# A change to a kernel

A Trainium2 kernel in Tile for eight cores. Each change is traced through the code before it is run; then its result is given, and at the end why.

## The inputs

From the reference program:

~~~python
D_MODEL = 1024
BATCH = 1
SEQ = 512
DEPTH = 1
RET_HEADS = 8
RET_DK = 64
RET_DV = 128
DN_HEADS = 8
DN_DK = 128
DN_DV = 128
CHUNK = 128
SHORT_CONV = 4
FFN_CONV = 3
D_FF = 2816
ROPE_BASE = 10000.0
EPS = 1e-6
GN_EPS = 1e-5
RET_QK = RET_HEADS * RET_DK
RET_V = RET_HEADS * RET_DV
DN_QK = DN_HEADS * DN_DK
DN_V = DN_HEADS * DN_DV
SPLITS = (RET_QK, RET_QK, RET_V, RET_V, DN_QK, DN_QK, DN_V, DN_V, DN_HEADS, DN_HEADS, D_MODEL, D_MODEL)
D_IN = sum(SPLITS)
DN_CONV_CH = 2 * DN_QK + DN_V
kernel_name = "retention_gated_deltanet_convffn_hybrid"
_drawn_inputs = setup_float32
def setup_float32(seed: int = 0) -> dict:
    key = jax.random.key(0)
    ks = jax.random.split(key, 20)
    f32 = jnp.float32
    nrm = lambda k, shape, s: jax.random.normal(k, shape, f32) * s
    dt = jnp.exp(jax.random.uniform(ks[6], (DEPTH, DN_HEADS), f32, np.log(1e-3), np.log(1e-1)))
    return {
        "x": jax.random.normal(ks[0], (BATCH, SEQ, D_MODEL), f32),
        "g_mix": 1.0 + nrm(ks[1], (DEPTH, D_MODEL), 0.05),
        "w_in": nrm(ks[2], (DEPTH, D_MODEL, D_IN), D_MODEL ** -0.5),
        "ret_norm_g": 1.0 + nrm(ks[3], (DEPTH, RET_V), 0.05),
        "dn_conv_w": nrm(ks[4], (DEPTH, SHORT_CONV, DN_CONV_CH), SHORT_CONV ** -0.5),
        "dn_a_log": jnp.log(jax.random.uniform(ks[5], (DEPTH, DN_HEADS), f32, 1.0, 16.0)),
        "dn_dt_bias": dt + jnp.log(-jnp.expm1(-dt)),
        "dn_norm_g": 1.0 + nrm(ks[7], (DEPTH, DN_DV), 0.05),
        "w_ret_br": nrm(ks[8], (DEPTH, RET_V, D_MODEL), RET_V ** -0.5),
        "w_dn_br": nrm(ks[9], (DEPTH, DN_V, D_MODEL), DN_V ** -0.5),
        "w_o": nrm(ks[10], (DEPTH, D_MODEL, D_MODEL), D_MODEL ** -0.5),
        "g_ffn": 1.0 + nrm(ks[11], (DEPTH, D_MODEL), 0.05),
        "w_up": nrm(ks[12], (DEPTH, D_MODEL, 2 * D_FF), D_MODEL ** -0.5),
        "ffn_conv_w": nrm(ks[13], (DEPTH, FFN_CONV, 2 * D_FF), FFN_CONV ** -0.5),
        "ffn_conv_b": nrm(ks[14], (DEPTH, 2 * D_FF), 0.01),
        "w_down": nrm(ks[15], (DEPTH, D_FF, D_MODEL), D_FF ** -0.5),
        "g_final": 1.0 + nrm(ks[16], (D_MODEL,), 0.05),
    }
def setup_float32(seed=0):
    import zlib
    import numpy as np
    out = dict(_drawn_inputs(seed))
    spreads = {}
    factors = {'ret_norm_g': 3.634, 'dn_norm_g': 3.374, 'ffn_conv_b': 8.0}
    for name, (base, spread) in spreads.items():
        noise = np.random.default_rng([zlib.crc32(name.encode()), seed]).standard_normal(out[name].shape)
        drawn = base * np.exp(spread * noise) if base else spread * noise
        out[name] = __import__('jax').numpy.asarray(drawn.astype(out[name].dtype))
    for name, factor in factors.items():
        out[name] = (out[name] * factor).astype(out[name].dtype)
    return out
def setup_inputs():
    return {k: jnp.asarray(v).astype(jnp.bfloat16) for k, v in setup_float32(0).items()}
~~~

## The kernel

This version passes the check below. Parts that the changes do not touch are left out, as marked.

~~~python
import numpy as np
import ml_dtypes
import concourse.bass as bass
from concourse import mybir
BF = mybir.dt.bfloat16
F32 = mybir.dt.float32
ACTF = mybir.ActivationFunctionType
ALU = mybir.AluOpType
NPB = ml_dtypes.bfloat16
T = 512
D = 1024
C = 128
NCH = 4
EPS = 1e-6
GN_EPS = 1e-5
FF = 2816
FFC = FF // 8
FTILES = [(0, 128), (128, 128), (256, 96)]
GROUPS = [list(range(8))]
def input_shard_spec():
    return {"w_down": (None, ("core_a", "core_b", "hbm"), None)}
def _consts():
    i = np.arange(128)
    ident = np.eye(128)
    sel = np.zeros((128, 4, 64))
    j = np.arange(64)
    for half in range(2):
        sel[64 * half + j, 2 * half, j] = 1.0
        sel[64 * half + j, 2 * half + 1, (j + 32) % 64] = 1.0
    sel = sel.reshape(128, 256)
    tri = (i[None, :] >= i[:, None]).astype(np.float64)
    tri_after = (i[None, :] < i[:, None]).astype(np.float64)
    up_incl = np.where(i[None, :] >= i[:, None], 0.0, -1e30)
    up_strict = np.where(i[None, :] > i[:, None], 0.0, -1e30)
    lo_strict_pos = -up_strict.T
    def blk(s):
        return i // s
    bd = (blk(16)[:, None] == blk(16)[None, :]).astype(np.float64)
    offs = []
    for s in (16, 32, 64):
        same = blk(2 * s)[:, None] == blk(2 * s)[None, :]
        offs.append((same & (blk(s)[:, None] < blk(s)[None, :])).astype(np.float64))
    cb = np.concatenate([ident, np.ones((128, 128)), tri, tri_after, up_incl, up_strict, lo_strict_pos, bd, *offs, sel], axis=1)
    return cb.astype(np.float32).astype(NPB)
def _head_tables():
    i = np.arange(128, dtype=np.float64)
    t = np.arange(T, dtype=np.float64)
    inv = 10000.0 ** (-np.arange(0, 64, 2, dtype=np.float64) / 64)
    ang = t[None, :] * inv[:, None]
    cos = np.concatenate([np.cos(ang), np.cos(ang)], axis=0)
    sin = np.concatenate([np.sin(ang), -np.sin(ang)], axis=0)
    tabs = []
    for h in range(8):
        lg = np.log(1.0 - 2.0 ** (-5.0 - h))
        xi = np.exp(lg * (t % 128 + 1.0))[None, :]
        c2 = np.concatenate([cos * xi, cos * 64.0 ** -0.5], axis=0)
        s2 = np.concatenate([sin * xi, sin * 64.0 ** -0.5], axis=0)
        dm = np.where(i[None, :] >= i[:, None], np.exp(-lg * (i[:, None] + 1.0)), 0.0)
        zeta = np.exp(lg * (127.0 - i))[:, None]
        cd = np.full((128, 1), np.exp(lg * 128))
        tabs.append(np.concatenate([c2, s2, dm, zeta, cd], axis=1))
    return np.stack(tabs).reshape(8 * 128, -1).astype(np.float32)
HT_W = 512 * 2 + 128 + 2
def kernel(tc, ins, outs):
    nc = tc.nc
    V, S, P, PE, SY = nc.vector, nc.scalar, nc.gpsimd, nc.tensor, nc.sync
    pid = SY.partition_id()
    pid_g = P.partition_id()
    x = ins["x"][0]
    w_in = ins["w_in"][0]
    cb_d = nc.inline_tensor(_consts(), name="cbt")
    ht_d = nc.inline_tensor(_head_tables(), name="htt")
    out = outs[0][0]
    with tc.sbuf_pool(name="sb", bufs=1) as sb, tc.psum_pool(name="ps", bufs=5) as psp, tc.psum_pool(name="psf", bufs=3) as psf, tc.manual_schedule(engines={mybir.EngineType.PE, mybir.EngineType.Activation}):
        def ps(name, shape=(128, 512), dt=F32):
            return psp.tile(list(shape), dt, name=name, tag="ps")
        def pf_(name, shape=(128, 512), dt=F32):
            return psf.tile(list(shape), dt, name=name, tag="psf")
        def t_(name, shape, dt=BF, tag=None):
            return sb.tile(list(shape), dt, name=name, tag=tag or name)
        xs = t_("xs", [128, 4, D])
        wt = {}
        for n in ("dk", "dq", "dv", "rqk", "rv", "rg", "dz", "gr", "gd"):
            wt[n] = t_("w_" + n, [128, 8, 128])
        wba = t_("wba", [128, 8, 2])
        cb = t_("cb", [128, 13 * 128])
# ... lines 87 to 98 left out
        def win(off, width):
            return w_in[:, bass.ds(pid * width + off, width)].rearrange("(k p) c -> p k c", p=128)
        xr = x.rearrange("(t p) d -> p t d", p=128)
        S.preload_act_table_set("natural_log_exp_and_others")
        S.dma_start(out=rowG[:], in_=ins["g_mix"][0].rearrange("(k p) -> k p", p=128))
        S.dma_start(out=cb[:, 0:256], in_=cb_d[:, 0:256])
        for t in range(4):
            SY.dma_start(out=xs[:, t, :], in_=xr[:, t, :])
        P.dma_start(out=rowC[:], in_=ins["dn_conv_w"][0].rearrange("k (j h c) -> k j h c", j=3, h=8)[:, :, bass.ds(pid_g, 1), :])
        P.dma_start(out=sc2[:, 0:1], in_=ins["dn_a_log"][0:1, bass.ds(pid_g, 1)].broadcast_to([128, 1]))
        P.dma_start(out=sc2[:, 1:2], in_=ins["dn_dt_bias"][0:1, bass.ds(pid_g, 1)].broadcast_to([128, 1]))
        SY.dma_start(out=cb[:, 256:], in_=cb_d[:, 256:])
        SY.dma_start(out=wba[:, :, 0:1], in_=w_in[:, bass.ds(pid + 7176, 1)].rearrange("(k p) c -> p k c", p=128))
        SY.dma_start(out=wba[:, :, 1:2], in_=w_in[:, bass.ds(pid + 7168, 1)].rearrange("(k p) c -> p k c", p=128))
        SY.dma_start(out=wt["dk"][:], in_=win(4096, 128))
        SY.dma_start(out=wt["dq"][:], in_=win(3072, 128))
        SY.dma_start(out=wt["dv"][:], in_=win(5120, 128))
        P.dma_start(out=rowB[0:1, :], in_=ins["ret_norm_g"][0:1, bass.ds(pid_g * 128, 128)])
        P.dma_start(out=rowB[1:2, :], in_=ins["dn_norm_g"][0:1, :])
        P.dma_start(out=rowB[2:10, :], in_=ins["g_ffn"][0].rearrange("(k p) -> k p", p=128))
        P.dma_start(out=rowB[10:18, :], in_=ins["g_final"].rearrange("(k p) -> k p", p=128))
# ... lines 120 to 131 left out
        for hf in range(2):
# ... lines 133 to 139 left out
        ident, onesb, tri, tri_after, mUi, mUs, mLs, mBD, mO0, mO1, mO2, _s0, _s1 = (cb[:, 128 * n:128 * n + 128] for n in range(13))
# ... lines 141 to 143 left out
        for e in (EPS, EPS * 128.0, GN_EPS):
            epst[e] = t_(f"eps{len(epst)}", [128, 1], F32)
            V.memset(epst[e][:], e)
        def rsq(dst, src, tmp, scale, eps):
            S.activation(tmp, src, ACTF.Ln, scale=scale, bias=epst[eps][0:tmp.shape[0]])
            S.activation(dst, tmp, ACTF.Exp, scale=-0.5)
        def load_lnexp():
            S.preload_act_table_set("natural_log_exp_and_others")
        def load_silu():
            S.preload_act_table_set("silu_and_others")
        def b4(m):
            return m.unsqueeze(1).broadcast_to([128, 4, 128])
        def c4(tl):
            return tl.rearrange("p (c i) -> p c i", c=4)
# ... lines 158 to 162 left out
        r_d = t_("r_d", [128, 8, 64])
        def a2a(cc, dst, src, k):
            inc = cc.remote_dma_broadcast_einops(dst, src, remote_sem=cc.sems[k], rearrange="R p S f -> S p R f")
            cc.wait_inc(cc.sems[k], inc, acquire=[dst])
        with tc.collective(replica_groups=GROUPS, shared_outs=[r_g[0][:], r_g[1][:], r_r[:], r_d[:]], sems=4) as cc:
            uT = t_("uT", [128, 8, T])
# ... lines 169 to 175 left out
            def warm(n):
                p = pf_("warm")
                for _ in range(n):
                    PE.matmul(p[:], wz[:, 0:128], wz[:], start=True, stop=True)
            warm(9)
            def sumsq(t):
                jk = sb.tile([128, D], BF, name="jk", tag=f"jk{t % 2}")
                if t % 2 == 0:
                    S.activation(jk[:], xs[:, t, :], ACTF.Square, accum_out=ss[t][:])
                else:
                    V.scalar_tensor_tensor(jk[:], xs[:, t, :], 1.0, xs[:, t, :], ALU.mult, ALU.mult, accum_out=ss[t][:])
            def xnorm(t):
                rsq(rs[t][:], ss[t][:], rs[t][:], 1.0 / D, EPS)
                V.tensor_scalar(xn[:, t, :], xs[:, t, :], rs[t][:], None, ALU.mult)
# ... lines 190 to 200 left out
            for h in range(2):
# ... lines 202 to 208 left out
                for pt, k0, k1, act_ in pts:
                    for k in range(k0, k1):
# ... lines 211 to 213 left out
                        else:
                            V.tensor_scalar(dst, pt[:, k - k0, :], parG[:, k:k + 1], None, ALU.mult)
            def projT(w, name, pool=ps):
                p = pool(name)
                for k in range(8):
                    PE.matmul(p[:], w(k), uT[:, k, :], start=(k == 0), stop=(k == 7))
                return p
            pzz = pf_("pzz", [128, 2, 4])
            def zz(c):
                for k in range(8):
                    PE.matmul(pzz[:, :, c], uT[:, k, c * 128:(c + 1) * 128], wba[:, k, :], start=(k == 0), stop=(k == 7))
# ... lines 225 to 235 left out
            xp = {}
            def conv_in(n, p, copy):
                xp[n] = t_("xp_" + n, [128, 3 + T])
                P.memset(xp[n][:, 0:3], 0.0)
                copy(xp[n][:, 3:], p[:])
# ... lines 241 to 262 left out
            V.tensor_copy(hl[:, 0], gl[:])
            V.tensor_tensor(hl[:, 1], gl[:], hl[:, 0], ALU.subtract)
            V.tensor_scalar(nhl[:], hl[:], -1.0, None, ALU.mult)
            y = {}
            def cs(c):
                return slice(c * 128, (c + 1) * 128)
            def g_conv(n, pool=ps):
                pcv = pool("pcv")
                for k in range(4):
                    PE.matmul(pcv[:], dgs[n, k][:], xp[n][:, k:k + T], start=(k == 0), stop=(k == 3))
                    yield .263
                y[n] = t_("y_" + n, [128, T])
                if n != "dv":
                    S.activation(y[n][:], pcv[:], ACTF.Silu)
                else:
                    xp["pcv"] = pcv
            def run(g):
                for _ in g:
                    pass
            conv_in("dq", p_dq, V.tensor_copy)
            load_silu()
            run(g_conv("dk"))
            run(g_conv("dq"))
            load_lnexp()
            def rowc(p, s, w, c, rhs, **kw):
                PE.matmul(p[:, cs(c)], hl[:, s, w, c:c + 1].broadcast_to([128, 128]), rhs, **kw)
            pc = pf_("pc", [128, 5, 4])
            for s in range(2):
                PE.matmul(pc[:, 4, :], tri, nhl[:, s, 0, :], start=(s == 0), stop=(s == 1))
            for s in range(2):
                PE.matmul(pc[:, 0, :], tri_after, hl[:, s, 0, :], start=(s == 0), stop=(s == 1))
            for s in range(2):
                PE.matmul(pc[:, 1, :], tri, hl[:, s, 0, :], start=(s == 0), stop=False)
                PE.matmul(pc[:, 1, :], ident, hl[:, s, 1, :], start=False, stop=(s == 1))
            for s in range(2):
                PE.matmul(pc[:, 2, :], ident, hl[:, s, 1, :], start=(s == 0), stop=(s == 1))
            for s in range(2):
                PE.matmul(pc[:, 3, :], onesb, hl[:, s, 0, :], start=(s == 0), stop=(s == 1))
            pcs = t_("pcs", [128, 5, 4], F32)
            V.tensor_copy(pcs[:], pc[:])
            def decay(p, dst, mask):
                for c in range(4):
                    V.scalar_tensor_tensor(dst[:, cs(c)], p[:, cs(c)], pcs[:, 4, c:c + 1], mask, ALU.add, ALU.add)
                S.activation(dst[:], dst[:], ACTF.Exp)
            pGb = pf_("pGb")
            for c in range(4):
                for s in range(2):
                    rowc(pGb, s, 1, c, ident, start=(s == 0), stop=False)
                    rowc(pGb, s, 0, c, tri, start=False, stop=(s == 1))
            ones_q = t_("ones_q", [128, 128])
            P.memset(ones_q[:], 128.0)
            def l2_sum(n, ones):
                sq = t_("sq_" + n, [128, T], tag="sq" + n)
                V.tensor_tensor(sq[:], y[n][:], y[n][:], ALU.mult)
                p = ps("pl2")
                PE.matmul(p[:], ones, sq[:], start=True, stop=True)
                return p
            def l2_fin(n, p, eps):
                e = t_("e_" + n, [128, T], F32, tag={"dk": "jk1", "dq": "jk0"}[n])
                r = t_("r_" + n, [128, T])
                rsq(r[:], p[:], e[:], 1.0, eps)
                V.tensor_tensor(y[n][:], y[n][:], r[:], ALU.mult)
                return y[n]
            pk = l2_sum("dk", onesb)
            pq = l2_sum("dq", ones_q[:])
            p_dv = projT(lambda k: wt["dv"][:, k, :], "pj")
            kT = l2_fin("dk", pk, EPS)
            LTb = t_("LTb", [128, T], F32)
            decay(pGb, LTb, mUs)
            qT = l2_fin("dq", pq, EPS * 128.0)
            cols = t_("cols", [128, 4, 4], F32)
            S.activation(cols[:], pcs[:, 0:4, :], ACTF.Exp)
            conv_in("dv", p_dv, S.copy)
            def tp4(src, pool=ps):
                p = pool("ptp", [128, 4, 128], BF)
                for c in range(4):
                    PE.transpose(p[:, c, :], src[:, c * 128:(c + 1) * 128], ident)
                return p
            def bc(col):
                return col.unsqueeze(2).broadcast_to([128, 4, 128])
            R = {}
            parB = t_("parB", [128, 18], F32)
            def g_mm(p, w):
                for k in range(8):
                    PE.matmul(p[:], wt[w][:, k, :], uT[:, k, :], start=(k == 0), stop=(k == 7))
                    yield .263
            def f_par():
                pp = pf_("ppB", [128, 18], BF)
                PE.transpose(pp[:], rowB[:], ident[0:18, 0:18])
                V.tensor_copy(parB[:], pp[:])
                yield .1
            def f_rqk():
                p = pf_("prq")
                yield from g_mm(p, "rqk")
                R["tc"] = t_("tc", [128, T])
                R["ts"] = t_("ts", [128, T])
                V.tensor_tensor(R["tc"][:], p[:], ht[:, 0:512], ALU.mult)
                V.tensor_tensor(R["ts"][:], p[:], ht[:, 512:1024], ALU.mult)
            def f_rot(n, h, eng):
                p = pf_("prot", [64, T])
                PE.matmul(p[:], sel[:, 2 * h, :], R["tc"][:], start=True, stop=False)
                yield .263
                PE.matmul(p[:], sel[:, 2 * h + 1, :], R["ts"][:], start=False, stop=True)
                yield .263
                R[n] = t_(n, [64, T])
                eng(R[n][:], p[:])
            def f_decay():
                p = pf_("pG")
                for c in range(4):
                    for s in range(2):
                        rowc(p, s, 0, c, tri, start=(s == 0), stop=(s == 1))
                    yield .13
                R["eG"] = t_("eG", [128, T], F32)
                S.activation(R["eG"][:], p[:], ACTF.Exp)
                R["LT"] = t_("LT", [128, T], F32)
                decay(p, R["LT"], mUi)
            def f_rv():
                p = pf_("prv", [128, 4, 128])
                for t in range(4):
                    for k in range(8):
                        PE.matmul(p[:, t, :], uT[:, k, t * 128:(t + 1) * 128], wt["rv"][:, k, :], start=(k == 0), stop=(k == 7))
                        yield .066
                mu = t_("mu", [128, 4], F32)
                V.reduce_sum(mu[:], p[:], axis=mybir.AxisListType.X)
                V.tensor_scalar(mu[:], mu[:], 1.0 / 128, None, ALU.mult)
                R["rv"] = t_("rv", [128, 4, 128])
                V.tensor_tensor(R["rv"][:], p[:], bc(mu[:]), ALU.subtract)
            def f_kz():
                p = pf_("pkz", [128, 4, 64], BF)
                for c in range(4):
                    PE.transpose(p[:, c, :], R["rk"][:, cs(c)], ident[0:64, 0:64])
                    yield .06
                R["kz"] = t_("kz", [128, 4, 64])
                S.activation(R["kz"][:], p[:], ACTF.Copy, scale=ht[:, 1152:1153])
            def f_sc():
                p = pf_("psc")
                for c in range(4):
                    PE.matmul(p[:, cs(c)], R["rk"][:, cs(c)], R["rq"][:, cs(c)], start=True, stop=True)
                    yield .066
                R["sc"] = t_("sc", [128, T])
                V.tensor_tensor(c4(R["sc"][:]), c4(p[:]), b4(ht[:, 1024:1152]), ALU.mult)
            def f_st():
                p = pf_("pSr", [64, 3, 128])
                Sr = [None]
                for c in range(3):
                    PE.matmul(p[:, c, :], R["kz"][:, c, :], R["rv"][:, c, :], start=True, stop=True)
                    yield .066
                for c in range(3):
                    s = t_(f"Sr{c}", [64, 128])
                    if c == 0:
                        V.tensor_copy(s[:], p[:, 0, :])
                    else:
                        V.scalar_tensor_tensor(s[:], Sr[c][:], ht[0:64, 1153:1154], p[:, c, :], ALU.mult, ALU.add)
                    Sr.append(s)
                R["Sr"] = Sr
            def f_pr():
                p = pf_("pr")
                for c in range(4):
                    PE.matmul(p[:, cs(c)], R["rv"][:, c, :], R["sc"][:, cs(c)], start=True, stop=(c == 0))
                    if c:
                        PE.matmul(p[:, cs(c)], R["Sr"][c][:], R["rq"][:, cs(c)], start=False, stop=True)
                    yield .13
                R["pr"] = p
            def f_gate(n, g):
                p = pf_("pz")
                yield from g_mm(p, n)
                R[n] = t_("zs_" + n, [128, T])
                S.activation(R[n][:], p[:], ACTF.Silu)
            def finish(p, zg, g, eps, dst, name, pool):
                sq = t_("fsq_" + name, [128, T], tag={"r": "sqdk", "d": "sqdq"}[name])
                S.activation(sq[:], p[:], ACTF.Square)
                pn = pool("pn")
                PE.matmul(pn[:], onesb, sq[:], start=True, stop=True)
                yield .263
                r = t_("fr_" + name, [128, T], F32, tag={"r": "w_dk", "d": "w_dq"}[name])
                m = t_("fm_" + name, [128, T])
                V.scalar_tensor_tensor(m[:], p[:], parB[:, g:g + 1], zg[:], ALU.mult, ALU.mult)
                rsq(r[:], pn[:], r[:], 1.0 / 128, eps)
                V.tensor_tensor(dst, m[:], r[:], ALU.mult)
            def f_ret():
                yield from finish(R["pr"], R["rg"], 0, GN_EPS, s_r[:].rearrange("p s i -> p (s i)"), "r", pf_)
                a2a(cc, r_r[:], s_r[:], 1)
            def f_gr():
                p = pf_("pgr")
                yield from g_mm(p, "gr")
                S.activation(s_g[0][:], p[:].rearrange("p (s i) -> p s i", s=8), ACTF.Tanh, scale=0.5)
                a2a(cc, r_g[0][:], s_g[0][:], 0)
            def f_gd():
                p = pf_("pgd")
                yield from g_mm(p, "gd")
                V.tensor_copy(s_g[1][:], p[:].rearrange("p (s i) -> p s i", s=8))
                a2a(cc, r_g[1][:], s_g[1][:], 3)
            def f_do(f):
                f()
                yield 0.0
            def f_dvs():
                S.activation(y["dv"][:], xp["pcv"][:], ACTF.Silu)
                yield 0.0
            fills = [f_par(), f_rqk(), f_rv(), f_rot("rq", 0, S.copy), f_rot("rk", 1, S.copy), f_decay(), f_kz(), g_conv("dv", pf_), f_sc(), f_do(load_silu), f_dvs(), f_st(), f_gate("dz", 1), f_gate("rg", 0), f_pr(), f_gr(),
                     f_do(load_lnexp), f_ret(), f_gd()]
            debt = [0.0]
            def F(budget):
                debt[0] += budget
                while fills and debt[0] > 0:
                    try:
                        debt[0] -= next(fills[0])
                    except StopIteration:
                        fills.pop(0)
            pg = ps("pg")
            for c in range(4):
                PE.matmul(pg[:, cs(c)], kT[:, cs(c)], kT[:, cs(c)], start=True, stop=True)
            AT = t_("AT", [128, T])
            Ad = t_("Ad", [128, T])
            AdT = t_("AdT", [128, T])
            V.tensor_tensor(AT[:], pg[:], LTb[:], ALU.mult)
            V.tensor_tensor(c4(AdT[:]), c4(AT[:]), b4(mBD), ALU.mult)
            F(1.0)
            pad = tp4(AdT)
            S.copy(c4(Ad[:]), pad[:])
            X1 = t_("X1", [128, T])
            V.tensor_tensor(c4(X1[:]), b4(ident), c4(AdT[:]), ALU.subtract)
            AO = []
            for l in range(3):
                a = t_(f"AO{l}", [128, T])
                P.tensor_tensor(c4(a[:]), c4(AT[:]), b4(mOff[l]), ALU.mult)
                AO.append(a)
            F(0.8)
            evn = [0]
            def ev(dst, p):
                evn[0] += 1
                if evn[0] % 2:
                    V.tensor_copy(dst, p)
                else:
                    S.copy(dst, p)
            def mm4(l, r):
                p = ps("ms")
                for c in range(4):
                    PE.matmul(p[:, cs(c)], l[:, cs(c)], r[:, cs(c)], start=True, stop=True)
                return p
            pairs = {}
            def out_tile(name):
                key = name[1:].rstrip("T") if name[0] != "A" else name.rstrip("T")
                tag = {"A2": "w_dk", "A4": "w_dq", "2": "w_dv", "4": "jk0", "8": "jk1"}.get(key)
                if tag:
                    if key not in pairs:
                        pairs[key] = t_("pair" + key, [128, 2, T], tag=tag)
                    return pairs[key][:, int(name[0] == "X" or name[-1] == "T"), :]
                return t_(name, [128, T])[:]
            def mmc(name, l, r, add=None, eng=None):
                p = mm4(l, r)
                o = out_tile(name)
                if add is None:
                    (eng or S.copy)(o, p[:])
                else:
                    V.tensor_tensor(o, p[:], add, ALU.add)
                return o
            T1 = t_("T1", [128, T])
            V.tensor_tensor(c4(T1[:]), b4(ident), c4(Ad[:]), ALU.subtract)
            X1, T1 = X1[:], T1[:]
            A2 = mmc("A2", AdT, Ad)
            A2T = mmc("A2T", Ad, AdT, eng=V.tensor_copy)
            F(1.2)
            A4 = mmc("A4", A2T, A2)
            X2 = mmc("X2", A2, X1, X1)
            A4T = mmc("A4T", A2, A2T)
            T2 = mmc("T2", X1, A2, T1)
            F(1.2)
            kn = tp4(kT)
            vk = t_("vk", [128, 4, 256])
            kdec = t_("kdec", [128, 4, 128])
            X4 = mmc("X4", A4, X2, X2)
            A8 = mmc("A8", A4T, A4)
            T4 = mmc("T4", X2, A4, T2)
            F(1.2)
            V.tensor_tensor(vk[:, :, 128:256], kn[:], bc(cols[:, 1, :]), ALU.mult)
            V.tensor_tensor(kdec[:], kn[:], bc(cols[:, 0, :]), ALU.mult)
            Tm = mmc("T8", X4, A8, T4)
            Xm = mmc("X8", A8, X4, X4)
            F(1.2)
            for l in range(3):
                p = mm4(AO[l], Tm)
                W = t_(f"W{l}", [128, T], tag=("xp_dk", "xp_dq", "W2")[l])
                V.tensor_tensor(c4(W[:]), b4(ident), c4(p[:]), ALU.subtract)
                F(1.2)
                if l < 2:
                    Tm2 = mmc(f"Tm{l}", Xm, W)
                    Xn = mmc(f"Xm{l}", W, Xm, eng=V.tensor_copy if l < 2 else None)
                    Tm = Tm2
                else:
                    Xn = mmc(f"Xm{l}", W, Xm, eng=V.tensor_copy if l < 2 else None)
                if l == 1:
                    pa = ps("pa")
                    for c in range(4):
                        PE.matmul(pa[:, cs(c)], kT[:, cs(c)], qT[:, cs(c)], start=True, stop=True)
                    at = t_("at", [128, T])
                    V.tensor_tensor(at[:], pa[:], R["LT"][:], ALU.mult)
                    qd = t_("qd", [128, T])
                    V.tensor_tensor(qd[:], qT[:], R["eG"][:], ALU.mult)
                    vn = tp4(y["dv"])
                    V.tensor_tensor(vk[:, :, 0:128], vn[:], bc(cols[:, 2, :]), ALU.mult)
                F(1.2)
                Xm = Xn
            uw = t_("uw", [128, 4, 256])
            for c2 in range(2):
                p = ps("puw", [128, 2, 256])
                for cc_ in range(2):
                    c = 2 * c2 + cc_
                    PE.matmul(p[:, cc_, :], Xm[:, cs(c)], vk[:, c, :], start=True, stop=True)
                (S.copy, V.tensor_copy)[c2](uw[:, 2 * c2:2 * c2 + 2, :], p[:])
            F(0.5)
            pM = ps("pM")
            pQ = ps("pQ")
            for c in range(1, 3):
                PE.matmul(pM[:, cs(c)], uw[:, c, 128:256], kdec[:, c, :], start=True, stop=True)
            for c in range(1, 4):
                PE.matmul(pQ[:, cs(c)], uw[:, c, 128:256], at[:, cs(c)], start=True, stop=True)
            QW = t_("QW", [128, T])
            MT = t_("MT", [128, 3, 128])
            for c in range(1, 3):
                V.scalar_tensor_tensor(MT[:, c, :], ident, cols[:, 3, c:c + 1], pM[:, cs(c)], ALU.mult, ALU.subtract)
            F(0.3)
            St = [None]
            for c in range(3):
                p = ps("pS", [128, 128])
                PE.matmul(p[:], kdec[:, c, :], uw[:, c, 0:128], start=True, stop=(c == 0))
                if c:
                    PE.matmul(p[:], MT[:, c, :], St[c][:], start=False, stop=True)
                s = t_(f"St{c}", [128, 128])
                S.copy(s[:], p[:])
                St.append(s)
                if c == 0:
                    V.tensor_tensor(QW[:, 128:], qd[:, 128:], pQ[:, 128:], ALU.subtract)
            po = ps("po")
            for c in range(4):
                PE.matmul(po[:, cs(c)], uw[:, c, 0:128], at[:, cs(c)], start=True, stop=(c == 0))
                if c:
                    PE.matmul(po[:, cs(c)], St[c][:], QW[:, cs(c)], start=False, stop=True)
            fin = finish(po, R["dz"], 1, EPS, s_d[:].rearrange("p s i -> p (s i)"), "d", ps)
            F(0.6)
            run(fin)
            a2a(cc, r_d[:], s_d[:], 2)
            F(100.0)
        r_u = t_("r_u", [128, 2, 8, 4, 64], tag="xs")
        r_y = [t_(f"r_y{n}", [128, 8, w, 64], tag=g) for n, (w, g) in enumerate(((4, "xn"), (2, "w_rv"), (2, "w_rg")))]
        s_y = [t_(f"s_y{n}", [128, 8, w, 64], tag=g) for n, (w, g) in enumerate(((4, "uT"), (2, "w_dz"), (2, "w_gr")))]
        s_o = [t_(f"s_o{h}", [64, 512], tag=("vk", "W2")[h]) for h in range(2)]
        r_oa = t_("r_oa", [64, 8, 512], tag="w_ret")
        r_ob = t_("r_ob", [64, 8, 512], tag="w_dn")
        def tokmm(name, w, rhs):
            p = ps(name, [128, 8, 64])
            for d in range(8):
                for k in range(8):
                    PE.matmul(p[:, d, :], w[:, k, d * 128:(d + 1) * 128], rhs[:, k, :], start=(k == 0), stop=(k == 7))
            return p
        m1 = t_("m1", [128, 8, 64], tag="tc")
        m2 = t_("m2", [128, 8, 64], tag="ts")
        thd = t_("thd", [128, 8, 64], F32, tag="LT")
        yr = tokmm("yr", w_ret, r_r)
        V.scalar_tensor_tensor(m1[:], r_g[0][:], 1.0, yr[:], ALU.add, ALU.mult)
        load_silu()
        S.activation(thd[:], r_g[1][:], ACTF.Tanh, scale=0.5)
        load_lnexp()
        with tc.collective(replica_groups=GROUPS, shared_outs=[r_u[:], r_y[0][:], r_y[1][:], r_y[2][:], r_oa[:], r_ob[:]], sems=7) as cc:
            pf = pf_("pf", [128, 3, 8], BF)
            for i, (o, n) in enumerate(FTILES):
                PE.transpose(pf[0:n, i, :], frows[:, o:o + n], ident[0:8, 0:8])
            fpar = t_("fpar", [128, 3, 8], F32)
            V.tensor_copy(fpar[:, 0:2, :], pf[:, 0:2, :])
# ... lines 631 to 642 left out
            ph = [(ps, pf_)[h]("ph", [128, 4, 64]) for h in range(2)]
            def wo(src, k0, first, last):
                for d in range(8):
                    for k in range(k0, k0 + 4):
                        PE.matmul(ph[d // 4][:, d % 4, :], w_o[:, k, d * 128:(d + 1) * 128], src[:, k, :], start=(first and d % 4 == 0 and k == k0), stop=(last and d % 4 == 3 and k == k0 + 3))
# ... lines 648 to 655 left out
            for h in range(2):
                V.scalar_tensor_tensor(hT[:, 4 * h:4 * h + 4], ph[h][:], 0.5, xoT[:, 4 * h:4 * h + 4], ALU.mult, ALU.add)
            def rstd64(src, name, parts):
                sq = t_("q_" + name, [128, 8, 64], tag="sqdq")
                pn = ps("pn64", [128, 64])
                for d0, d1 in parts:
                    S.activation(sq[:, d0:d1], src[:, d0:d1], ACTF.Square)
                    for k in range(d0, d1):
                        PE.matmul(pn[:], onesb, sq[:, k, :], start=(k == 0), stop=(k == 7))
                r = t_("rr_" + name, [128, 64], F32)
                rsq(r[:], pn[:], r[:], 1.0 / D, EPS)
                return r[:].unsqueeze(1).broadcast_to([128, 8, 64])
# ... lines 668 to 673 left out
            for hf in range(2):
                dst = r_u[:, hf].rearrange("p r k i -> p r (k i)")
                inc = cc.remote_dma_broadcast_einops(dst, s_u[:, 4 * hf:4 * hf + 4].rearrange("p k i -> p (k i)"), remote_sem=cc.sems[hf], repeat="R p f -> S p R f")
                cc.wait_inc(cc.sems[hf], inc, acquire=[dst])
            load_silu()
            act = t_("act", [128, 3, T])
# ... lines 680 to 683 left out
            def upmm(i, hf, k0, k1):
                o, n = FTILES[i]
                for k in range(k0, k1):
                    PE.matmul(ups[i, hf][0:n].rearrange("p (r i) -> p r i", r=8), w_up[:, k, hf * FFC + o:hf * FFC + o + n], r_u[:, k // 4, :, k % 4, :], start=(k == 0), stop=(k == 7))
            cva = {i: t_(f"a0_{i}", [128, 2, T], F32, tag=("tmpA2", "ht")[i]) for i in range(2)}
            def tap(i, hf):
                n = FTILES[i][1]
                a0, p = cva[i][:, hf, :], ups[i, hf]
                S.activation(a0[0:n], p[0:n], ACTF.Identity, scale=fpar[0:n, i, 3 * hf + 2:3 * hf + 3], bias=fpar[0:n, i, 6 + hf:7 + hf])
                V.scalar_tensor_tensor(a0[0:n, 1:], p[0:n, 0:T - 1], fpar[0:n, i, 3 * hf + 1:3 * hf + 2], a0[0:n, 1:], ALU.mult, ALU.add)
                V.scalar_tensor_tensor(a0[0:n, 2:], p[0:n, 0:T - 2], fpar[0:n, i, 3 * hf:3 * hf + 1], a0[0:n, 2:], ALU.mult, ALU.add)
            def glu(i):
                n = FTILES[i][1]
                sg = t_(f"sg{i}", [128, T], tag=("A", "AT")[i])
                S.activation(sg[0:n], cva[i][0:n, 0, :], ACTF.Silu)
                V.tensor_tensor(act[0:n, i, :], cva[i][0:n, 1, :], sg[0:n], ALU.mult)
# ... lines 700 to 716 left out
            upmm(2, 1, 0, 8)
            S.copy(upp[1][:, 2:], ups[2, 1][0:96])
            pcf = []
            def cmm(hf):
                pcf.append((ps, pf_)[hf]("pcf"))
                for k in range(3):
                    PE.matmul(pcf[hf][0:96], dgf[3 * hf + k][:], upp[hf][:, k:k + T], start=(k == 0), stop=(k == 2))
            pds = {}
            def down(d, i, first, last):
                n = FTILES[i][1]
                if first:
                    pds[d] = (ps, pf_)[d % 2]("pdn")
                PE.matmul(pds[d][:], w_dw[0:n, i, d * 128:(d + 1) * 128], act[0:n, i, :], start=first, stop=last)
            EX = [(0, 4), (4, 6), (6, 8)]
            cmm(0)
            for d in range(3):
                down(d, 0, True, False)
            cmm(1)
            sg2 = t_("sg2", [128, T], tag="at")
            S.activation(sg2[0:96], pcf[0][0:96], ACTF.Silu, bias=fpar[0:96, 2, 6:7])
            V.scalar_tensor_tensor(act[0:96, 2, :], pcf[1][0:96], fpar[0:96, 2, 7:8], sg2[0:96], ALU.add, ALU.mult)
            for d in range(3):
                down(d, 1, False, False)
            down(3, 0, True, False)
            down(3, 1, False, False)
            for x_, (d0, d1) in enumerate(EX):
                for d in range(d0, d1):
                    if d >= 4:
                        down(d, 0, True, False)
                        down(d, 1, False, False)
                    down(d, 2, False, True)
                    (V.tensor_copy, S.copy)[d % 2](s_y[x_][:, :, d - d0, :], pds[d][:].rearrange("p (s i) -> p s i", s=8))
                a2a(cc, r_y[x_][:].rearrange("p r d i -> p r (d i)"), s_y[x_][:].rearrange("p r d i -> p r (d i)"), 2 + x_)
            load_lnexp()
            yo = t_("yo", [128, 8, 64], F32, tag="LT")
            for x_, (d0, d1) in enumerate(EX):
                p = ps("psum", [128, d1 - d0, 64])
                for r in range(8):
                    PE.matmul(p[:], ident, r_y[x_][:, r], start=(r == 0), stop=(r == 7))
                V.tensor_tensor(yo[:, d0:d1, :], p[:], hT[:, d0:d1, :], ALU.add)
            yg = t_("yg", [128, 8, 64], F32, tag="tmpC")
            P.tensor_tensor(yg[:], yo[:], parB[:, 10:18].unsqueeze(2).broadcast_to([128, 8, 64]), ALU.mult)
            r3 = rstd64(yo, "y", EX)
            ob = t_("ob", [128, 8, 64], tag="rk")
            V.tensor_tensor(ob[:], yg[:], r3, ALU.mult)
            for hf in range(2):
                pot = ps("pot", [64, 4, 128], BF)
                for k in range(4):
                    PE.transpose(pot[:, k, :], ob[:, 4 * hf + k, :], ident)
                (V.tensor_copy, S.copy)[hf](s_o[hf][:], pot[:].rearrange("p k c -> p (k c)"))
                r_o = (r_oa, r_ob)[hf]
                inc = cc.remote_dma_broadcast_einops(r_o[:], s_o[hf][:], remote_sem=cc.sems[5 + hf], repeat="R p f -> S p R f")
                cc.wait_inc(cc.sems[5 + hf], inc, acquire=[r_o[:]])
        for hf in range(2):
            SY.dma_start(out=out.rearrange("(r p) c -> p r c", p=64)[:, :, 512 * hf:512 * hf + 512], in_=(r_oa, r_ob)[hf][:])
~~~

## The check

Each version is built for the chip and then run in the instruction-level simulator with its race detector on. The run must end, and the outputs must be finite and agree with the reference within bounds. A version can fail by a data race, a semaphore race, a deadlock, NaN or inf, wrong values, a read of memory that it has not written, or a refusal by the build. The simulator fills memory that was never written with NaN and refuses most reads of bytes that still belong to an earlier tile. Tile gives a tile its slot at its first write; tiles of one tag take their slots in the order in which the code first writes them, while other ready work may be reordered; a deadlock over slots is found when the kernel is built. The race detector takes semaphore waits and drains, with what follows from them, as order. Queue order serves between TensorE's matmuls and transposes, except in the row-tile case below; on another engine it does not order a compute instruction's write after an earlier compute instruction's read, whatever the distance. It also counts as data races, when nothing orders them, two engines on one PSUM bank and 32-partition quadrant, reads included; two matmuls from different row tiles of one tiling mode into one bank and quadrant; and two Pool instructions in which different Q7 cores both read or both write the same 16 partitions, the cores being counted from each operand's start partition. A wait on an engine's compute instruction covers its earlier compute instructions. Most reads of SBUF or PSUM bytes last written under another tensor's name are refused, padding included.

## Change 1, to the kernel above

~~~diff
--- before.py
+++ after.py
@@ -71,7 +71,7 @@
     cb_d = nc.inline_tensor(_consts(), name="cbt")
     ht_d = nc.inline_tensor(_head_tables(), name="htt")
     out = outs[0][0]
-    with tc.sbuf_pool(name="sb", bufs=1) as sb, tc.psum_pool(name="ps", bufs=5) as psp, tc.psum_pool(name="psf", bufs=3) as psf, tc.manual_schedule(engines={mybir.EngineType.PE, mybir.EngineType.Activation}):
+    with tc.sbuf_pool(name="sb", bufs=1) as sb, tc.psum_pool(name="ps", bufs=4) as psp, tc.psum_pool(name="psf", bufs=4) as psf, tc.manual_schedule(engines={mybir.EngineType.PE, mybir.EngineType.Activation}):
         def ps(name, shape=(128, 512), dt=F32):
             return psp.tile(list(shape), dt, name=name, tag="ps")
         def pf_(name, shape=(128, 512), dt=F32):
@@ -300,10 +300,9 @@
                 PE.matmul(pc[:, 3, :], onesb, hl[:, s, 0, :], start=(s == 0), stop=(s == 1))
             pcs = t_("pcs", [128, 5, 4], F32)
             V.tensor_copy(pcs[:], pc[:])
-            def decay(p, dst, mask):
+            def decay_sum(p, dst, mask):
                 for c in range(4):
                     V.scalar_tensor_tensor(dst[:, cs(c)], p[:, cs(c)], pcs[:, 4, c:c + 1], mask, ALU.add, ALU.add)
-                S.activation(dst[:], dst[:], ACTF.Exp)
             pGb = pf_("pGb")
             for c in range(4):
                 for s in range(2):
@@ -328,7 +327,8 @@
             p_dv = projT(lambda k: wt["dv"][:, k, :], "pj")
             kT = l2_fin("dk", pk, EPS)
             LTb = t_("LTb", [128, T], F32)
-            decay(pGb, LTb, mUs)
+            decay_sum(pGb, LTb, mUs)
+            S.activation(LTb[:], LTb[:], ACTF.Exp)
             qT = l2_fin("dq", pq, EPS * 128.0)
             cols = t_("cols", [128, 4, 4], F32)
             S.activation(cols[:], pcs[:, 0:4, :], ACTF.Exp)
@@ -351,6 +351,11 @@
                 PE.transpose(pp[:], rowB[:], ident[0:18, 0:18])
                 V.tensor_copy(parB[:], pp[:])
                 yield .1
+            wsum = t_("wsum", [128, 8], F32)
+            V.reduce_sum(wsum[:], wt["rv"][:], axis=mybir.AxisListType.X)
+            P.tensor_scalar(wsum[:], wsum[:], -1.0 / 128, None, ALU.mult)
+            wrc = wt["rv"]
+            P.tensor_tensor(wrc[:], wt["rv"][:], wsum[:].unsqueeze(2).broadcast_to([128, 8, 128]), ALU.add)
             def f_rqk():
                 p = pf_("prq")
                 yield from g_mm(p, "rqk")
@@ -375,18 +380,17 @@
                 R["eG"] = t_("eG", [128, T], F32)
                 S.activation(R["eG"][:], p[:], ACTF.Exp)
                 R["LT"] = t_("LT", [128, T], F32)
-                decay(p, R["LT"], mUi)
+                decay_sum(p, R["LT"], mUi)
+            def lt_exp():
+                S.activation(R["LT"][:], R["LT"][:], ACTF.Exp)
             def f_rv():
                 p = pf_("prv", [128, 4, 128])
                 for t in range(4):
                     for k in range(8):
-                        PE.matmul(p[:, t, :], uT[:, k, t * 128:(t + 1) * 128], wt["rv"][:, k, :], start=(k == 0), stop=(k == 7))
+                        PE.matmul(p[:, t, :], uT[:, k, t * 128:(t + 1) * 128], wrc[:, k, :], start=(k == 0), stop=(k == 7))
                         yield .066
-                mu = t_("mu", [128, 4], F32)
-                V.reduce_sum(mu[:], p[:], axis=mybir.AxisListType.X)
-                V.tensor_scalar(mu[:], mu[:], 1.0 / 128, None, ALU.mult)
                 R["rv"] = t_("rv", [128, 4, 128])
-                V.tensor_tensor(R["rv"][:], p[:], bc(mu[:]), ALU.subtract)
+                S.copy(R["rv"][:], p[:])
             def f_kz():
                 p = pf_("pkz", [128, 4, 64], BF)
                 for c in range(4):
@@ -458,8 +462,8 @@
             def f_dvs():
                 S.activation(y["dv"][:], xp["pcv"][:], ACTF.Silu)
                 yield 0.0
-            fills = [f_par(), f_rqk(), f_rv(), f_rot("rq", 0, S.copy), f_rot("rk", 1, S.copy), f_decay(), f_kz(), g_conv("dv", pf_), f_sc(), f_do(load_silu), f_dvs(), f_st(), f_gate("dz", 1), f_gate("rg", 0), f_pr(), f_gr(),
-                     f_do(load_lnexp), f_ret(), f_gd()]
+            fills = [f_par(), f_rqk(), f_rv(), f_rot("rq", 0, S.copy), f_rot("rk", 1, S.copy), g_conv("dv", pf_), f_kz(), f_sc(), f_decay(), f_st(), f_do(lt_exp), f_do(load_silu), f_dvs(),
+                     f_gate("dz", 1), f_gr(), f_gate("rg", 0), f_pr(), f_do(load_lnexp), f_ret(), f_gd()]
             debt = [0.0]
             def F(budget):
                 debt[0] += budget
@@ -494,10 +498,12 @@
                     V.tensor_copy(dst, p)
                 else:
                     S.copy(dst, p)
-            def mm4(l, r):
+            def mm4(l, r, plus=None):
                 p = ps("ms")
                 for c in range(4):
-                    PE.matmul(p[:, cs(c)], l[:, cs(c)], r[:, cs(c)], start=True, stop=True)
+                    PE.matmul(p[:, cs(c)], l[:, cs(c)], r[:, cs(c)], start=True, stop=plus is None)
+                    if plus is not None:
+                        PE.matmul(p[:, cs(c)], ident, plus[:, cs(c)], start=False, stop=True)
                 return p
             pairs = {}
             def out_tile(name):
@@ -508,8 +514,8 @@
                         pairs[key] = t_("pair" + key, [128, 2, T], tag=tag)
                     return pairs[key][:, int(name[0] == "X" or name[-1] == "T"), :]
                 return t_(name, [128, T])[:]
-            def mmc(name, l, r, add=None, eng=None):
-                p = mm4(l, r)
+            def mmc(name, l, r, add=None, eng=None, plus=None):
+                p = mm4(l, r, plus)
                 o = out_tile(name)
                 if add is None:
                     (eng or S.copy)(o, p[:])
@@ -521,29 +527,29 @@
             X1, T1 = X1[:], T1[:]
             A2 = mmc("A2", AdT, Ad)
             A2T = mmc("A2T", Ad, AdT, eng=V.tensor_copy)
-            F(1.2)
+            F(1.3)
             A4 = mmc("A4", A2T, A2)
             X2 = mmc("X2", A2, X1, X1)
             A4T = mmc("A4T", A2, A2T)
             T2 = mmc("T2", X1, A2, T1)
-            F(1.2)
+            F(1.3)
             kn = tp4(kT)
             vk = t_("vk", [128, 4, 256])
             kdec = t_("kdec", [128, 4, 128])
             X4 = mmc("X4", A4, X2, X2)
             A8 = mmc("A8", A4T, A4)
             T4 = mmc("T4", X2, A4, T2)
-            F(1.2)
+            F(1.3)
             V.tensor_tensor(vk[:, :, 128:256], kn[:], bc(cols[:, 1, :]), ALU.mult)
             V.tensor_tensor(kdec[:], kn[:], bc(cols[:, 0, :]), ALU.mult)
             Tm = mmc("T8", X4, A8, T4)
-            Xm = mmc("X8", A8, X4, X4)
-            F(1.2)
+            Xm = mmc("X8", A8, X4, plus=X4)
+            F(1.3)
             for l in range(3):
                 p = mm4(AO[l], Tm)
                 W = t_(f"W{l}", [128, T], tag=("xp_dk", "xp_dq", "W2")[l])
                 V.tensor_tensor(c4(W[:]), b4(ident), c4(p[:]), ALU.subtract)
-                F(1.2)
+                F(1.3)
                 if l < 2:
                     Tm2 = mmc(f"Tm{l}", Xm, W)
                     Xn = mmc(f"Xm{l}", W, Xm, eng=V.tensor_copy if l < 2 else None)
@@ -560,7 +566,7 @@
                     V.tensor_tensor(qd[:], qT[:], R["eG"][:], ALU.mult)
                     vn = tp4(y["dv"])
                     V.tensor_tensor(vk[:, :, 0:128], vn[:], bc(cols[:, 2, :]), ALU.mult)
-                F(1.2)
+                F(1.3)
                 Xm = Xn
             uw = t_("uw", [128, 4, 256])
             for c2 in range(2):
@@ -570,28 +576,33 @@
                     PE.matmul(p[:, cc_, :], Xm[:, cs(c)], vk[:, c, :], start=True, stop=True)
                 (S.copy, V.tensor_copy)[c2](uw[:, 2 * c2:2 * c2 + 2, :], p[:])
             F(0.5)
-            pM = ps("pM")
-            pQ = ps("pQ")
-            for c in range(1, 3):
-                PE.matmul(pM[:, cs(c)], uw[:, c, 128:256], kdec[:, c, :], start=True, stop=True)
-            for c in range(1, 4):
-                PE.matmul(pQ[:, cs(c)], uw[:, c, 128:256], at[:, cs(c)], start=True, stop=True)
-            QW = t_("QW", [128, T])
-            MT = t_("MT", [128, 3, 128])
-            for c in range(1, 3):
-                V.scalar_tensor_tensor(MT[:, c, :], ident, cols[:, 3, c:c + 1], pM[:, cs(c)], ALU.mult, ALU.subtract)
-            F(0.3)
+            pS = [ps("pS", [128, 128]) for c in range(2)]
             St = [None]
-            for c in range(3):
-                p = ps("pS", [128, 128])
+            def state(c):
+                p = pS[c] if c < 2 else ps("pS", [128, 128])
                 PE.matmul(p[:], kdec[:, c, :], uw[:, c, 0:128], start=True, stop=(c == 0))
                 if c:
                     PE.matmul(p[:], MT[:, c, :], St[c][:], start=False, stop=True)
                 s = t_(f"St{c}", [128, 128])
-                S.copy(s[:], p[:])
+                V.tensor_copy(s[:], p[:])
                 St.append(s)
-                if c == 0:
-                    V.tensor_tensor(QW[:, 128:], qd[:, 128:], pQ[:, 128:], ALU.subtract)
+            QW = t_("QW", [128, T])
+            MT = t_("MT", [128, 3, 128])
+            state(0)
+            pM = ps("pM")
+            pQ = pf_("pQ")
+            for c in range(1, 3):
+                PE.matmul(pM[:, cs(c)], uw[:, c, 128:256], kdec[:, c, :], start=True, stop=True)
+            for c in range(1, 3):
+                V.scalar_tensor_tensor(MT[:, c, :], ident, cols[:, 3, c:c + 1], pM[:, cs(c)], ALU.mult, ALU.subtract)
+            for c in range(1, 4):
+                PE.matmul(pQ[:, cs(c)], uw[:, c, 128:256], at[:, cs(c)], start=True, stop=True)
+            F(0.3)
+            state(1)
+            V.tensor_tensor(QW[:, 128:], qd[:, 128:], pQ[:, 128:], ALU.subtract)
+            F(0.3)
+            state(2)
+            F(0.3)
             po = ps("po")
             for c in range(4):
                 PE.matmul(po[:, cs(c)], uw[:, c, 0:128], at[:, cs(c)], start=True, stop=(c == 0))
@@ -754,16 +765,25 @@
                 for r in range(8):
                     PE.matmul(p[:], ident, r_y[x_][:, r], start=(r == 0), stop=(r == 7))
                 V.tensor_tensor(yo[:, d0:d1, :], p[:], hT[:, d0:d1, :], ALU.add)
-            yg = t_("yg", [128, 8, 64], F32, tag="tmpC")
-            P.tensor_tensor(yg[:], yo[:], parB[:, 10:18].unsqueeze(2).broadcast_to([128, 8, 64]), ALU.mult)
-            r3 = rstd64(yo, "y", EX)
-            ob = t_("ob", [128, 8, 64], tag="rk")
-            V.tensor_tensor(ob[:], yg[:], r3, ALU.mult)
+            ygT = t_("ygT", [128, 8, 64], tag="rk")
+            sqy = t_("q_y", [128, 8, 64], tag="sqdq")
+            pny = pf_("pny", [64, 1])
+            pots = [ps("pot", [64, 4, 128], BF) for _ in range(2)]
+            for d0, d1 in EX:
+                V.tensor_tensor(ygT[:, d0:d1], yo[:, d0:d1], parB[:, 10 + d0:10 + d1].unsqueeze(2).broadcast_to([128, d1 - d0, 64]), ALU.mult)
+                S.activation(sqy[:, d0:d1], yo[:, d0:d1], ACTF.Square)
+                for k in range(d0, d1):
+                    PE.matmul(pny[:], sqy[:, k, :], onesb[:, 0:1], start=(k == 0), stop=(k == 7))
+                for k in range(d0, d1):
+                    PE.transpose(pots[k // 4][:, k % 4, :], ygT[:, k, :], ident)
+            ry = t_("ry", [64, 1], F32)
+            rsq(ry[:], pny[:], ry[:], 1.0 / D, EPS)
             for hf in range(2):
-                pot = ps("pot", [64, 4, 128], BF)
-                for k in range(4):
-                    PE.transpose(pot[:, k, :], ob[:, 4 * hf + k, :], ident)
-                (V.tensor_copy, S.copy)[hf](s_o[hf][:], pot[:].rearrange("p k c -> p (k c)"))
+                src = pots[hf][:].rearrange("p k c -> p (k c)")
+                if hf == 0:
+                    V.tensor_scalar(s_o[0][:], src, ry[:], None, ALU.mult)
+                else:
+                    S.activation(s_o[1][:], src, ACTF.Copy, scale=ry[:])
                 r_o = (r_oa, r_ob)[hf]
                 inc = cc.remote_dma_broadcast_einops(r_o[:], s_o[hf][:], remote_sem=cc.sems[5 + hf], repeat="R p f -> S p R f")
                 cc.wait_inc(cc.sems[5 + hf], inc, acquire=[r_o[:]])
~~~

### Trace

1. The hunks, in order.
- Pools: tag `ps` goes from 5 to 4 banks, `psf` from 3 to 4.
- `decay` becomes `decay_sum`; its Exp moves to the callers, LTb at once and `R["LT"]` in `lt_exp`.
- New `wsum` [128,8] F32; `wt["rv"]` is centred in place on Pool.
- `f_rv` reads `wrc` and evacuates with `S.copy`; `mu` goes.
- `fills` is reordered.
- `mm4`/`mmc` gain `plus`, used for X8; six `F(1.2)` lines become 1.3.
- The state section: `pS` tiles, `state(c)`, `pQ` in `psf`, pM before pQ, copies on V.
- The tail: `ygT` (tag rk), `sqy` (tag sqdq), `pny` [64,1], two `pots`, `ry`; the scale is applied after the transpose.

2. PSUM total: 4 + 4 = 8 tiles of at most 2 KiB, the 8 banks per partition. It fits.

3. Can four `ps` banks deadlock, with PE and ScalarE in written order? A cycle needs a fifth tile written before a reader of the first four.
- l2 stretch: pk, pq, p_dv are 3 live, and their readers are written before `pg`.
- Doubling: `kn` is held across X4, A8 and T4, but each "ms" tile is read inside its own `mmc`; 2 live.
- State: pS[0] is read in `state(0)`; then come pM, pS[1], pS, po. pS[1] is created early but gets its slot only at its write, after pM, whose readers are written before.
- FFN: after `S.copy(upp[1][:, 2:], ups[2, 1][0:96])`, `ps` takes pcf[0], pds[0], pds[2]: 3. pds[4] comes after pds[0] to pds[3] are copied.
- The pools of `ups` and most calls of its readers lie in left-out lines (680 to 683, 700 to 716), as do the transposes at 202 to 208. Nothing printed holds five `ps` tiles, so no cycle is shown.

4. `psf`: pcv of dv is held from `g_conv` to `f_dvs`, while pkz, psc, pG and pSr pass one at a time, each with its readers in its own generator. `R["pr"]` is held from `f_pr` to `f_ret`, with pn beside it. pQ joins pgd after that. At most 3 are live.

5. Are fill results written before the main line reads them? Costs accumulate: f_par .1; f_rqk 2.204; f_rv 4.316; two rots 5.368; dv conv 6.42; kz 6.66; sc 6.924; decay 7.444; st 7.642; then lt_exp, load_silu and dvs at zero cost; dz 9.746; gr 11.85; rg 13.954; pr 14.474; load_lnexp; ret 14.737; gd 16.841. Budgets before `at`: 1.0 + 0.8 + 4 × 1.3 + 3 × 1.3 = 10.9. That exceeds 7.642, so `R["LT"]` is already exponentiated, and `R["eG"]` and `y["dv"]` exist when `at`, `qd` and `vn` are traced. Dependencies inside the list also hold: rq and rk before kz and sc, kz and rv before st, Sr and sc before pr, rg and pr before ret.

6. Activation sets. eG and `lt_exp` (Exp) precede load_silu. Between load_silu and load_lnexp come Silu, Tanh and copies; Tanh after load_silu also occurs for `thd`. `run(fin)` needs Ln and Exp: the budget by then is 10.9 + 1.3 + 2.6 + 0.5 + 0.9 + 0.6 = 16.8, past 14.474. So load_lnexp is issued first. Issue order of the exchanges stays gr, ret, d, gd at the end: gd's tail needs more than 16.8, so it falls in `F(100.0)`. Each has its own semaphore, 0 to 3, and the order is the same on every core.

7. Centring. `V.reduce_sum(wsum[:], wt["rv"][:], ...)` sums over the 128 outputs for each (p,k); Pool multiplies by -1/128 and adds. The mean over c of Σ u·w equals Σ u·mean(w), so subtracting it from the weights equals the removed `mu`, up to bf16 rounding of the weights. Does the in-place add race? Out and in are the same elements, reads precede writes, and all operands start at partition 0, so core k stays in its 16 partitions. The Trainium skill's GPSIMD page warns only of partitions that a different core wrote. Vector to Pool to PE edges come from tile access tracking. Operands are SBUF only, as Pool needs. The writer of w_rv is a load among left-out lines; the old kernel read the same tile from PE, under the same name. The later reuse by `r_y1` follows `f_rv`'s matmuls.

8. `plus`: for c = 0, l·r starts and leaves the group open, then `ident` times X4 chunk 0 adds with start=False. The start for c = 1 clears the whole bank's bits by the PSUM rule, but chunk 0 is finished; c = 3 ends likewise. No two groups are interleaved. ident.T·X4 = X4, so X8 = p + X4 as before. "X8" lands in pair "8" index 1 and T8 in index 0, while X4 is pair "4": no overwrite.

9. State arithmetic. `St=[None]`; state(0) appends St0 at index 1; state(1) reads MT[1] and St[1]; state(2) reads MT[2] and St[2]. MT 1 and 2 are written before state(1). `QW[:, 128:]` reads the pQ columns 128 to 511, all written by c = 1..3, and po reads QW only for c ≥ 1. V reads pM while PE writes pQ in another bank. Same mathematics as before.

10. Tail. `pny` is sqy[:,k,:] (K=128, M=64) times ones [128,1]: a per-token sum over 8 k, start only at k=0. Could a transpose between EX parts clear its bits? pots lie in `ps` banks, pny in a `psf` bank; the clearing stays in its own bank. Each pot is [64,4,128] bf16, 1 KiB per partition, matching the bf16 `ygT`; slices k%4 are each written once, overwriting. They write contiguous even runs, so the pairing warning in the PSUM page is met.

11. `rsq(ry)`: the bias slice is [0:64], Ln then Exp in place, after `load_lnexp()`. Vector reads PSUM bf16 with a [64,1] F32 scalar, ScalarE Copy takes `scale=ry[:]`; output is SBUF bf16 [64,512]. Both pots are fully written before the reads by PE dependencies. Columns 10+d0 to 10+d1 of parB are g_final rows, so token·g·r is the old product. ygT reuses tag rk (1 KiB both), as `ob` did; sqy keeps q_y's tag.

12. No printed line gives a fault. The riskiest new access is the in-place centring of `wt["rv"]`, closed by same-core partitions and tracked edges; next, the cut to four `ps` banks, where the printed lines keep at most about three tiles live. The remaining doubt is `ups`, whose lines are left out. The forecast is a pass.

Verdict before the run: it passes the check (chance of passing: 83 in 100).

### Result

The version passed the check.

## Why change 1 passed

A near version deadlocked:

~~~text
concourse.bass_interp.DeadlockException: Deadlock detected!
Tile wrc_491 (needed by I-492, InstTensorTensor from kernel.py::358) is waiting for a slot of tag 'w_rv' of pool 'sb' (bufs=1); all of that tag's slots are held by w_rv_114.
If the tiles on a line above must be live at the same time, raise bufs= for their tag or give some of them another tag.
Core 0, ins I-549, InstMatmult from kernel.py::390 deadlocked waiting for instruction I-492, InstTensorTensor from kernel.py::358 to complete in instruction I-549
Core 0, ins I-550, InstMatmult from kernel.py::390 deadlocked waiting for instruction I-492, InstTensorTensor from kernel.py::358 to complete in instruction I-550
[cut]
~~~

From that version to this one:

~~~diff
--- before.py
+++ after.py
@@ -355,5 +355,5 @@
             V.reduce_sum(wsum[:], wt["rv"][:], axis=mybir.AxisListType.X)
             P.tensor_scalar(wsum[:], wsum[:], -1.0 / 128, None, ALU.mult)
-            wrc = t_("wrc", [128, 8, 128], tag="w_rv")
+            wrc = wt["rv"]
             P.tensor_tensor(wrc[:], wt["rv"][:], wsum[:].unsqueeze(2).broadcast_to([128, 8, 128]), ALU.add)
             def f_rqk():
~~~

The easiest place to break is the in-place centring of the `rv` weights. `wrc = wt["rv"]` makes the result the same tile as the input, so `P.tensor_tensor(wrc[:], wt["rv"][:], ...)` asks for no new slot in tag `w_rv`. Reads and writes name the same elements, all operands start at partition 0, and `V.reduce_sum` reads the tile before Pool overwrites it, an order Tile derives from the tile accesses.

The near version differed only in `wrc = t_("wrc", [128, 8, 128], tag="w_rv")`. The pool is opened with `bufs=1`, so the new tile's first write needed the one slot. The message says that slot was held by `w_rv_114`, the tile which that same instruction, I-492, reads. The old tile cannot be released before its last reader, and that reader cannot start before the release. The matmuls I-549 and I-550 then waited for I-492. The rule, one slot per tag at `bufs=1` and a slot taken at first write, comes from the code, the rules of the check and the message.

The other risk, four `ps` banks instead of five, also held: the build found no slot cycle.

The trace in hindsight. The forecast was right. Step 7 decided it on the arithmetic and the Pool access, and step 12 named the same line as the riskiest; neither asked about a new slot of tag `w_rv` for the result, which is the fault the near version shows and which the alias removes. Recounted: fill costs reach 7.642 after `f_st` against a budget of 10.9 before `at`, and 14.474 after `f_pr` against 16.8 before `run(fin)`. Steps 3 and 7 rested partly on left-out lines, for `ups`, the early transposes and the load of `w_rv`. The pass settles the doubt over four `ps` and four `psf` banks for the build, and `pny`, `pots` and the X8 group for the simulator; the chip is not run.

To carry over. When a weight tile is transformed once and the result shares its tag in a pool with `bufs=1`, check whether the instruction that first writes the result also reads the old tile: a new tile then waits for a slot its own input holds, while writing into the same tile needs none.
